# Transformer forward pass: recurrent mixing, product-key experts, two attentions, feed-forwards

A Trainium2 kernel in raw Bass, and a series of changes to it. Each change is traced through the code, then its result is given.

SP streams every weight piece of `STREAM` through a four-slot ring in `raw`; ACT copies each piece into `high`, DVE subtracts to form `low`, and PE multiplies with both parts. The stream position of a piece fixes its slot and the counts in `slot_loaded`, `slot_high`, `slot_low` and `slot_done` that its users await. In four query rounds, which also project 20 of the 128 experts early, DVE selects the top keys, and their weights and indices are transposed into `chosen`. DVE then builds one-hot blocks in `h_tok` for four tokens at a time, PE multiplies them into banks 0 to 3, ACT copies 108 expert weights per token to the arena, and DVE weighs the 20 early ones. The remaining experts, both attentions and both feed-forwards follow, each engine in its own program order with semaphores between engines.

## The inputs

The reference program's inputs, by name, type and shape:

~~~text
x: float32 [1, 256, 1024]
norm1_g: float32 [1, 1024]
w_in: float32 [1, 1024, 7168]
conv_a_w: float32 [1, 4, 1024]
conv_a_b: float32 [1, 1024]
w_a: float32 [1, 8, 128, 128]
b_a: float32 [1, 1024]
w_x: float32 [1, 8, 128, 128]
b_x: float32 [1, 1024]
lru_lambda: float32 [1, 1024]
conv_b_w: float32 [1, 3, 1024]
w_out: float32 [1, 1024, 1024]
norm2_g: float32 [1, 1024]
peer_wq: float32 [1, 1024, 2048]
peer_subkeys: float32 [1, 8, 2, 128, 128]
peer_u: float32 [1, 16384, 1024]
peer_v: float32 [1, 16384, 1024]
final_g: float32 [1024]
positions_2: int32 [1, 256]
diff_w_qkv_2: float32 [1, 1024, 3072]
diff_lambda_q1_2: float32 [1, 64]
diff_lambda_k1_2: float32 [1, 64]
diff_lambda_q2_2: float32 [1, 64]
diff_lambda_k2_2: float32 [1, 64]
diff_subln_g_2: float32 [1, 128]
diff_w_o_2: float32 [1, 1024, 1024]
fox_w_in_2: float32 [1, 1024, 3088]
fox_b_f_2: float32 [1, 16]
fox_w_o_2: float32 [1, 1024, 1024]
mla_w_down_2: float32 [0, 1024, 672]
mla_q_norm_g_2: float32 [0, 384]
mla_kv_norm_g_2: float32 [0, 256]
mla_w_uq_2: float32 [0, 384, 1536]
mla_w_ukv_2: float32 [0, 256, 2048]
mla_w_o_2: float32 [0, 1024, 1024]
moba_w_qkv_2: float32 [0, 1024, 3072]
moba_w_o_2: float32 [0, 1024, 1024]
ffn_w_in_2: float32 [2, 1024, 5632]
ffn_conv_w_2: float32 [2, 3, 2816]
ffn_conv_b_2: float32 [2, 2816]
ffn_w_out_2: float32 [2, 2816, 1024]
ln1_g_2: float32 [2, 1024]
ln1_b_2: float32 [2, 1024]
ln2_g_2: float32 [2, 1024]
ln2_b_2: float32 [2, 1024]
~~~

## The kernel

This version passes the check below. Parts that the changes do not touch are left out, as marked.

~~~python
import math
from contextlib import ExitStack
import numpy as np
import concourse.bass as bass
from concourse import mybir
F32 = mybir.dt.float32
F32R = mybir.dt.float32r
I32 = mybir.dt.int32
U32 = mybir.dt.uint32
ALU = mybir.AluOpType
ACT = mybir.ActivationFunctionType
AX = mybir.AxisListType
SEQ, D = 256, 1024
PARTS = 128
TB = SEQ // PARTS
KC = D // PARTS
HALF = 512
EPS_RMS, EPS_LN = 1e-6, 1e-5
MIX_GROUPS = 7
HEADS, NKEYS, TOPK = 8, 128, 16
D_FF = 2816
FF_CHUNKS = D_FF // PARTS
ALPHA = 4 ** 0.25
LAMBDA_INIT = 0.8 - 0.6 * math.exp(0.0)
SCALE = 64 ** -0.5
MASKED = -1e30
GELU_C, GELU_A = math.sqrt(2.0 / math.pi), 0.044715
TWO_PI_PARTS = (6.28125, 0.0019350051879882812, 3.019916050561733e-07)
ROUND = 1.5 * 2.0 ** 23
G1, CA, CAB, BA, BX, LAM, CB, G2, SP4, NSP4, HBA, HBX = 0, 1, 5, 6, 7, 8, 9, 12, 13, 14, 15, 16
NP = 17
IDENT, PERM, IOTA, FREQ, HSEL = 0, 128, 256, 384, 385
NCONST = 401
EARLY_OF_ROUND = (4, 4, 4, 8)
EARLY = sum(EARLY_OF_ROUND)
LATE = NKEYS - EARLY
ARENA = 32768
class Chain:
    def __init__(self, eng, sem):
        self.eng, self.sem, self.base, self.n = eng, sem, 0, 0
        self.it, self.per = None, 0
    def enter(self, it, per, rounds_before=0):
        self.it, self.per = it, per
        self.start, self.first = self.base + self.n, rounds_before
        self.base, self.n = self.start, 0
    def leave(self, rounds):
        assert self.n == self.per, (self.n, self.per)
        self.base, self.n, self.it = self.start + rounds * self.per, 0, None
    def step(self, ins):
        ins.then_inc(self.sem, 1)
        self.n += 1
        return ins
    def wait(self):
        if self.it is None:
            self.eng.wait_ge(self.sem, self.base + self.n)
        else:
            self.eng.wait_ge(self.sem, (self.it - self.first) * self.per + (self.base + self.n))
    def link(self, ins):
        self.step(ins)
        self.wait()
STREAM = [("mix", 8 * KC), ("mix_out", KC), ("query", 16), ("expert", NKEYS + LATE),
          ("diff_v", KC), ("diff_qk", 16), ("diff_out", KC), ("ffn0", 3 * FF_CHUNKS),
          ("fox_v", KC), ("fox_f", 1), ("fox_qk", 16), ("fox_out", KC), ("ffn1", 3 * FF_CHUNKS)]
TOTAL = sum(n for _, n in STREAM)
RING = 4
def start_of(phase):
    count = 0
    for name, n in STREAM:
        if name == phase:
            return count
        count += n
    raise KeyError(phase)
class Piece:
    def __init__(self, phase, k, it=0, per=0):
        assert per % RING == 0 or isinstance(it, int)
        self.n = (start_of(phase) if phase else 0) + k
        self.it, self.per = it, per
        if isinstance(it, int):
            self.n, self.it, self.per = self.n + it * per, 0, 0
    @property
    def slot(self):
        return self.n % RING
    @property
    def before(self):
        return self.n // RING if isinstance(self.it, int) else self.it * (self.per // RING) + self.n // RING
    @property
    def count(self):
        return self.n // RING + 1 if isinstance(self.it, int) else self.it * (self.per // RING) + (self.n // RING + 1)
    @property
    def loads(self):
        return 16 * self.count if isinstance(self.it, int) else self.it * (16 * self.per // RING) + 16 * (self.n // RING + 1)
    def later(self, k):
        p = Piece(None, 0)
        p.n, p.it, p.per = self.n + k, self.it, self.per
        return p
def piece_u(j, it=0):
    return Piece("expert", j if j < 3 else 2 * j - 2, it, 8)
def piece_v(j, it=0):
    return Piece("expert", 2 * j + 3, it, 8) if j < LATE - 3 else Piece("expert", j + LATE, it, 4)
def piece_gate(l, n, it=0):
    return Piece(f"ffn{l}", 3 * n - 1 if n else 0, it, 12)
def piece_up(l, n, it=0):
    return Piece(f"ffn{l}", 3 * n if n else 1, it, 12)
def piece_out(l, n, it=0):
    return Piece(f"ffn{l}", 3 * n + 4 if n < FF_CHUNKS - 1 else 3 * n + 2, it, 12)
def build(nc, x, w_mix, w_gate, w_out, w_query, keys, u_tab, v_tab, diff_qk, diff_v, diff_out,
# ... lines 107 to 109 left out
    with ctx:
        def sb(name, shape, dt=F32):
            return ctx.enter_context(nc.sbuf_tensor(name, shape, dt))
        def sem(name):
            return ctx.enter_context(nc.semaphore(name))
# ... lines 115 to 128 left out
        ps = ctx.enter_context(nc.psum_tensor("ps", [PARTS, 8 * HALF], F32))
        def bank(b, lo=0, n=HALF):
            return ps[:, b * HALF + lo:b * HALF + lo + n]
        def cols(t, p, lo=0, n=D):
            return t[:, p.slot * D + lo:p.slot * D + lo + n]
        def part(lo, n):
            return arena[:, lo:lo + n]
        def at(t, start, n):
            return t[:, bass.ds(start, n)]
        def chunk_of(t, k):
            return t[:, k * SEQ:(k + 1) * SEQ]
        def weights_of(token, j, j_end):
            return arena[:, :].rearrange("p (j t) -> p j t", t=SEQ)[:, j:j_end, bass.ds(token, 4)].rearrange("p j t -> p t j")
        def coefficients(j, it):
            return coef[j % 2] if j < LATE else at(arena, it * (4 * SEQ) + j * SEQ, SEQ)
        def scattered(g):
            return bank(g).rearrange("p (t j) -> p t j", t=4)
        def turned_part(t, n):
            return t[:, :].rearrange("p (c t) -> p c t", c=KC)[:, 4 * (n % 2):4 * (n % 2) + 4, n // 2 * PARTS:(n // 2 + 1) * PARTS]
        ident = consts[:, IDENT:IDENT + PARTS]
        perm = consts[:, PERM:PERM + PARTS]
        iota = consts[:, IOTA:IOTA + PARTS]
        freq = consts[:, FREQ:FREQ + 1]
        head_sel = consts[:, HSEL:HSEL + 16]
        one_hot = [h_tok[:, 512 * n:512 * n + 512] for n in range(2)]
        one_hot_w = [h_tok[:, 1024 + 512 * n:1536 + 512 * n] for n in range(2)]
        coef = [h_tok[:, SEQ * n:SEQ * n + SEQ] for n in range(2)]
        chosen = raw[:, (RING - 1) * D:(RING - 1) * D + 3 * SEQ]
        tmp = part(18944, TB * D)
        rows = part(20992, 2 * D)
        mask = part(23040, 512)
        ones256 = part(23552, SEQ)
        ones = part(23552, PARTS)
        rope = part(23808, 2 * SEQ)
        h_back = part(24320, TB * D)
        angles = part(26368, 2 * SEQ)
        turns = part(26880, SEQ)
        lambdas = part(27136, 4 * 64)
        lam_prod = part(27392, 128)
        M_OUT = 0
# ... lines 169 to 218 left out
        slot_loaded, slot_high, slot_low, slot_done = (
            [sem(f"slot_{what}{s}") for s in range(RING)] for what in ("loaded", "high", "low", "done"))
        x_loaded, consts_loaded, small_loaded = sem("x_loaded"), sem("consts_loaded"), sem("small_loaded")
        keys_loaded, rows_loaded, pos_loaded = sem("keys_loaded"), sem("rows_loaded"), sem("pos_loaded")
        stored, bias_loaded, mask_loaded = sem("stored"), sem("bias_loaded"), sem("mask_loaded")
        h_kept, h_back_loaded = sem("h_kept"), sem("h_back_loaded")
        turned_high, xc_high, merged_high, coef_high = (
            sem(n) for n in ("turned_high", "xc_high", "merged_high", "coef_high"))
        xc_low, merged_low, coef_low = (sem(n) for n in ("xc_low", "merged_low", "coef_low"))
        dve_steps, act_steps = sem("dve_steps"), sem("act_steps")
        pool_ready = sem("pool_ready")
        h_ready, sumsq_ready, var_ready, rstd_ready = (sem(n) for n in ("h_ready", "sumsq_ready", "var_ready", "rstd_ready"))
        normed, turned, xT_ready = sem("normed"), sem("turned"), sem("xT_ready")
        lam_neg, lam_exp, params_ready = sem("lam_neg"), sem("lam_exp"), sem("params_ready")
        pst_ready, xc_ready, vb_ready, cv_done = (sem(n) for n in ("pst_ready", "xc_ready", "vb_ready", "cv_done"))
        bb_used, sq_ready, inner_ready, tg_ready = (sem(n) for n in ("bb_used", "sq_ready", "inner_ready", "tg_ready"))
        ga_used, tm_ready, tm_used, ri_ready = (sem(n) for n in ("ga_used", "tm_ready", "tm_used", "ri_ready"))
        tt_ready, decay_ready, m_ready, root_ready = (sem(n) for n in ("tt_ready", "decay_ready", "m_ready", "root_ready"))
        merged_ready = sem("merged_ready")
        q_ready, score_done, sc_ready, sc_used = (sem(n) for n in ("q_ready", "score_done", "sc_ready", "sc_used"))
        shifted_ready, exp_ready, sel_ready, sel_turned, chosen_ready = (
            sem(n) for n in ("shifted_ready", "exp_ready", "sel_ready", "sel_turned", "chosen_ready"))
        one_hots_ready, scat_done, w_written = sem("one_hots_ready"), sem("scat_done"), sem("w_written")
        gelu_ready, coef_ready = sem("gelu_ready"), sem("coef_ready")
        xf_ready, early_done, early_gelu, early_weighed = (
            sem(n) for n in ("xf_ready", "early_done", "early_gelu", "early_weighed"))
        early_loaded = [sem(f"early_loaded{n}") for n in range(4)]
        angle_ready, rope_ready, lamdot_ready, lamexp_ready = (
            sem(n) for n in ("angle_ready", "rope_ready", "lamdot_ready", "lamexp_ready"))
        att_sems = []
        for kind in ("diff", "fox"):
            att_sems.append({n: sem(f"{kind}_{n}") for n in (
                "v_ready", "qk_ready", "rotated", "rope_done", "scores_done", "max_ready", "probs_ready",
                "mixed_ready", "turned", "turned_ready", "pv_done", "osq_ready", "ovar_ready",
                "orstd_ready", "o_ready", "masked")})
# ... lines 254 to 256 left out
        def rounds(eng, n, body):
            body(0)
            with eng.Fori(1, n) as it:
                body(it)
        def opening(it):
            return isinstance(it, int) and it == 0
        def following(it, e):
            return (it, 1) if e == 0 else (it + 1, 0)
        def all_pairs(eng, body, n=4, chain=None, steps=0, last_steps=0):
            body(0, 0)
            body(0, 1)
            with eng.Fori(1, n - 1) as it:
                if chain:
                    chain.enter(it, steps, 1)
# ... lines 271 to 276 left out
        def expert_steps(eng, step):
            step(0, 0)
            with eng.Fori(0, (LATE - 4) // 4) as it:
                for j in range(1, 5):
                    step(j, it)
            step(LATE - 3, 0)
            with eng.Fori(0, EARLY // 4) as it:
                for j in range(LATE - 2, LATE + 2):
                    step(j, it)
            for j in range(NKEYS - 2, NKEYS):
                step(j, 0)
# ... lines 288 to 299 left out
        def _(sp):
            def load(p, src, n=D):
                if not (isinstance(p.before, int) and p.before == 0):
                    sp.wait_ge(slot_low[p.slot], p.before)
                sp.dma_start(cols(raw, p, 0, n), src).then_inc(slot_loaded[p.slot], 16)
            def pick(t, i):
                return t[i] if isinstance(i, int) else t[bass.ds(i, 1)].rearrange("o p n -> (o p) n")
            def mix_round(c):
                for g in range(MIX_GROUPS):
                    load(Piece("mix", g, c, 8), pick(w_mix[g], c))
                load(Piece("mix", 7, c, 8), pick(w_gate, c), 2 * PARTS)
            rounds(sp, KC, mix_round)
            sp.dma_start(keysT, keys).then_inc(keys_loaded, 16)
            for k in range(KC):
                load(Piece("mix_out", k), w_out[k])
            p = 0
            for it, early in enumerate(EARLY_OF_ROUND):
                for q in range(4 * it, 4 * it + 4):
                    load(Piece("query", q), w_query[q])
                if it == 3:
                    for j in range(3):
                        load(piece_u(j), u_tab[j])
                if it == 0:
                    sp.wait_ge(merged_ready, KC)
                for p in range(p, p + early):
                    if p >= 4:
                        sp.wait_ge(early_done, p - 3)
                    sp.dma_start(early_u[p % 4], u_tab[LATE + p]).then_inc(early_loaded[p % 4], 16)
                p += 1
                if it == 0:
                    sp.wait_ge(h_ready, TB)
                    sp.dma_start(h_saved, h_tok[:, :]).then_inc(h_kept, 16)
            sp.wait_ge(one_hots_ready, SEQ // 4)
            def expert_step(j, it):
                if j == NKEYS - 2:
                    sp.wait_ge(coef_low, LATE)
                    sp.wait_ge(h_kept, 16)
                    sp.dma_start(h_back, h_saved).then_inc(h_back_loaded, 16)
                    sp.dma_start(rope[:, 0:SEQ].bitcast(I32), positions_in.partition_broadcast(PARTS)).then_inc(pos_loaded, 16)
                    sp.dma_start(mask, mask_in).then_inc(mask_loaded, 16)
                load(piece_v(j, it), pick(v_tab, it * 4 + j))
                if j < LATE - 3:
                    load(piece_u(j + 3, it), pick(u_tab, it * 4 + (j + 3)))
            expert_steps(sp, expert_step)
            def attention_weights(kind, v_src, qk_src, out_src):
                for k in range(KC):
                    load(Piece(f"{kind}_v", k), v_src[k])
                if kind == "fox":
                    load(Piece("fox_f", 0), fox_f)
                with sp.Fori(0, 4) as it:
                    for n in range(4):
                        load(Piece(f"{kind}_qk", n, it, 4), pick(qk_src, it * 4 + n))
                for k in range(KC):
                    load(Piece(f"{kind}_out", k), out_src[k])
            def ffn_weights(l):
                def step(n, it):
                    if n < FF_CHUNKS - 1:
                        load(piece_gate(l, n + 1, it), pick(ffn_in[l], it * 8 + (2 * n + 2)))
                        load(piece_up(l, n + 1, it), pick(ffn_in[l], it * 8 + (2 * n + 3)))
                    load(piece_out(l, n, it), pick(ffn_out[l], it * 4 + n))
                load(piece_gate(l, 0), ffn_in[l][0])
                load(piece_up(l, 0), ffn_in[l][1])
                ffn_steps(sp, step)
            attention_weights("diff", diff_v, diff_qk, diff_out)
            ffn_weights(0)
            attention_weights("fox", fox_v, fox_qk, fox_out)
            ffn_weights(1)
            for b in range(TB):
                sp.wait_ge(normed, 6 * TB + b + 1)
                sp.dma_start(out[:, b, :], h_tok[:, b * D:(b + 1) * D]).then_inc(stored, 16)
            sp.wait_ge(stored, 16 * TB)
        @block.gpsimd
        def _(pool):
            pool.memset(stats[:, :], -0.5).then_inc(pool_ready, 1)
            def inverse_roots(first, last):
                for n in range(TB * first, TB * last):
                    b = slice(n % TB, n % TB + 1)
                    pool.wait_ge(var_ready, n + 1)
                    pool.tensor_tensor(rstd[:, b], var[:, b], halfpow[:, b], ALU.pow).then_inc(rstd_ready, 1)
# ... lines 379 to 387 left out
        def _(a):
# ... lines 389 to 395 left out
            def load_rows(first, n):
                for r in range(n):
                    a.dma_start(rows[:, r * D:(r + 1) * D], rows_in[first + r:first + r + 1, :].partition_broadcast(PARTS)
                                ).then_inc(rows_loaded, 16)
            def sum_squares(k, centred):
                for b in range(TB):
                    if k >= 1:
                        a.wait_ge(h_ready, TB * (k - 1) + b + 1)
                    bias = negmean[:, b:b + 1] if centred else 0.0
                    a.activation(tmp[:, b * D:(b + 1) * D], h_tok[:, b * D:(b + 1) * D], ACT.Square,
                                 bias=bias, accum_out=sumsq[:, b:b + 1]).then_inc(sumsq_ready, 1)
            def take_high(p, n=D):
                a.wait_ge(slot_loaded[p.slot], p.loads)
                if not (isinstance(p.before, int) and p.before == 0):
                    a.wait_ge(slot_done[p.slot], p.before)
                a.activation(cols(high, p, 0, n), cols(raw, p, 0, n), ACT.Copy).then_inc(slot_high[p.slot], 1)
            def ahead(p, n=D):
                if p.n + RING < TOTAL:
                    take_high(p.later(RING), n)
# ... lines 415 to 432 left out
            a.wait_ge(lam_neg, 1)
            a.activation(part(mx + 4200, KC), part(mx + 4200, KC), ACT.Exp, scale=-1.0).then_inc(lam_exp, 1)
            a.wait_ge(lamdot_ready, 1)
            a.activation(lam2, lam2, ACT.Exp).then_inc(lamexp_ready, 1)
            def take_root(n):
                a.wait_ge(m_ready, n)
                a.activation(root, msq, ACT.Sqrt).then_inc(root_ready, 1)
            def mix_round(c):
# ... lines 441 to 444 left out
                if later:
                    take_root(c)
                    a.wait_ge(cv_done, c)
                a.activation(vb_sb, bank(1, 0, SEQ), ACT.Copy).then_inc(vb_ready, 1)
                a.wait_ge(xc_ready, c + 1)
                if later:
                    a.wait_ge(slot_done[3], piece[7].later(-8).count)
                a.activation(chunk_of(yh, 0), xc, ACT.Copy).then_inc(xc_high, 1)
                ahead(piece[3], 2 * PARTS)
                ahead(piece[4])
# ... lines 455 to 458 left out
                a.wait_ge(inner_ready, c + 1)
                a.activation(tg, inner, ACT.Tanh, scale=GELU_C).then_inc(tg_ready, 1)
                ahead(piece[6])
                if later:
                    a.wait_ge(tm_used, c)
                a.activation(tm, bank(4), ACT.Tanh, scale=0.5).then_inc(tm_ready, 1)
                ahead(piece[7])
                a.wait_ge(pst_ready, c + 1)
                if later:
                    a.wait_ge(merged_ready, c)
                a.activation(tr, bank(5, 0, SEQ), ACT.Tanh, scale=0.5, bias=pst[:, HBA:HBA + 1])
                a.activation(ti, bank(5, SEQ, SEQ), ACT.Tanh, scale=0.5, bias=pst[:, HBX:HBX + 1]).then_inc(ri_ready, 1)
                a.wait_ge(ri_ready, c + 1)
                a.activation(tt, tr, ACT.Tanh, scale=pst[:, SP4:SP4 + 1], bias=pst[:, SP4:SP4 + 1]).then_inc(tt_ready, 1)
                a.activation(decay, tr, ACT.Exp, scale=pst[:, NSP4:NSP4 + 1],
                             bias=pst[:, NSP4:NSP4 + 1]).then_inc(decay_ready, 1)
            rounds(a, KC, mix_round)
            for c in range(KC):
                if c == KC - 1:
                    take_root(KC)
                a.wait_ge(merged_ready, c + 1)
                a.activation(chunk_of(xh, c), part(M_OUT + c * SEQ, SEQ), ACT.Copy).then_inc(merged_high, 1)
            for c in range(KC):
                ahead(Piece("mix_out", c))
# ... lines 483 to 485 left out
            for it in range(4):
                for q in range(4):
                    p = Piece("query", 4 * it + q)
                    a.wait_ge(slot_done[p.slot], p.count)
                    if it >= 1:
                        a.wait_ge(score_done, it)
                    a.activation(qs[:, q * SEQ:(q + 1) * SEQ], bank(4 + q, 0, SEQ), ACT.Copy).then_inc(q_ready, 1)
                    if 4 * it + q < 15:
                        ahead(p)
# ... lines 495 to 497 left out
                for b in range(TB):
                    ins = a.activation(sc[it % 2][:, b * HALF:(b + 1) * HALF], bank(2 * (it % 2) + b), ACT.Copy)
                ins.then_inc(sc_ready, 1)
                for early in range(early, early + EARLY_OF_ROUND[it]):
                    a.wait_ge(early_done, early + 1)
                    a.activation(part((LATE + early) * SEQ, SEQ), bank(4 + early % 4, 0, SEQ), ACT.Gelu_apprx_tanh
                                 ).then_inc(early_gelu, 1)
                early += 1
            a.wait_ge(shifted_ready, 1)
            a.activation(sel[:, 0:SEQ], sel[:, 0:SEQ], ACT.Exp).then_inc(exp_ready, 1)
            for b in range(2):
                a.wait_ge(sel_turned, b + 1)
                n = (2 - b) * SEQ
                a.activation(chosen[:, b * HALF:b * HALF + n], bank(b, 0, n), ACT.Copy).then_inc(chosen_ready, 1)
            with a.Fori(0, SEQ // 16) as it:
                for g in range(4):
                    a.wait_ge(scat_done, it * 4 + (g + 1))
                    a.activation(weights_of(it * 16 + 4 * g, 0, LATE), scattered(g)[:, :, 0:LATE], ACT.Copy).then_inc(w_written, 1)
            def gelu_block(j, it=0, first=False):
                p = piece_u(j, it)
                a.wait_ge(slot_done[p.slot], p.count)
                if not first:
                    a.wait_ge(coef_low, it * 4 + (j - 1))
                a.activation(coef[j % 2], bank(4 + j % 4, 0, SEQ), ACT.Gelu_apprx_tanh).then_inc(gelu_ready, 1)
            def coef_high_part(j, it=0, first=False):
                if j < LATE:
                    a.wait_ge(coef_ready, it * 4 + (j + 1))
                if not first:
                    p = piece_v(j - 2, it)
                    a.wait_ge(slot_done[p.slot], p.count)
                a.activation(chunk_of(yh, j % 2), coefficients(j, it), ACT.Copy).then_inc(coef_high, 1)
            def expert_step(j, it):
                if j + 2 < LATE:
                    gelu_block(j + 2, it)
                ahead(piece_v(j, it))
                if j + 2 < NKEYS:
                    coef_high_part(j + 2, it)
                if j + 3 < LATE:
                    ahead(piece_u(j + 3, it))
            a.wait_ge(scat_done, SEQ // 4)
            gelu_block(0, first=True)
            gelu_block(1, first=True)
            take_high(piece_v(0))
            coef_high_part(0, first=True)
            coef_high_part(1, first=True)
            for j in range(3):
                ahead(piece_u(j))
            expert_steps(a, expert_step)
            load_rows(0, 1)
            a.dma_start(fbias[0:16, :], forget_bias_in).then_inc(bias_loaded, 16)
            sum_squares(2, False)
            evacuate_turned(2)
            load_rows(1, 2)
            a.wait_ge(angle_ready, 1)
            a.activation(rope, angles, ACT.Sin).then_inc(rope_ready, 1)
            def attention(kind, s):
                for k in range(KC):
                    ahead(Piece(f"{kind}_v", k))
                for b in range(4):
                    ins = a.activation(v_tok[:, b * HALF:(b + 1) * HALF], bank(b), ACT.Copy)
                ins.then_inc(s["v_ready"], 1)
                if kind == "fox":
                    ahead(Piece("fox_f", 0))
                    a.wait_ge(fz_ready, 1)
                    a.activation(fz_e, fz_e, ACT.Exp, scale=-1.0).then_inc(fexp_ready, 1)
                def qk_out(it, e):
                    k_piece = Piece(f"{kind}_qk", 2 * e + 1, it, 4)
                    a.wait_ge(slot_done[k_piece.slot], k_piece.count)
                    if not opening(it):
                        a.wait_ge(s["rope_done" if kind == "diff" else "scores_done"], it * 2 + (e - 1))
                    a.activation(qk[e], bank(4), ACT.Copy).then_inc(s["qk_ready"], 1)
                def pair(it, e, last=False):
                    n1 = it * 2 + (e + 1)
                    for n in range(2):
# ... lines 572 to 580 left out
                    if kind == "diff":
                        a.activation(pT[:, 0:384], bank(6, 0, 384), ACT.Copy).then_inc(s["turned_ready"], 1)
                        a.wait_ge(s["pv_done"], n1)
                        for b in range(TB):
# ... lines 585 to 592 left out
            def output(kind, k_turn):
                evacuate_turned(k_turn)
                for k in range(KC):
                    ahead(Piece(f"{kind}_out", k))
            def ffn(l):
                s = ffn_sems[l]
                def hidden(n, it=0, first=False):
                    ahead(piece_gate(l, n, it))
                    a.wait_ge(s["conv_ready"], it * 4 + (n + 1))
# ... lines 602 to 604 left out
                    if not first:
                        p = piece_out(l, n - 2, it)
                        a.wait_ge(slot_done[p.slot], p.count)
                    a.activation(chunk_of(yh, n % 2), hid[n % 2], ACT.Copy).then_inc(s["hid_high"], 1)
                def step(n, it):
                    if n + 1 < FF_CHUNKS:
                        hidden(n + 1, it, first=(opening(it) and n == 0))
                    ahead(piece_out(l, n, it))
# ... lines 613 to 631 left out
        def _(pe):
            def turn(k, src, norm=None):
                for n in range(4):
                    t = n // 2
                    if norm is not None:
                        pe.wait_ge(normed, TB * norm + t + 1)
                    for i in range(4):
                        c = 4 * (n % 2) + i
                        ins = pe.transpose(bank(n, i * PARTS, PARTS), src[:, t * D + c * PARTS:t * D + (c + 1) * PARTS], ident)
                    ins.then_inc(turned, 1)
            def products(dst, left, right, start, stop):
                pe.matmul(dst, left[1], right[0], start=start, stop=False)
                pe.matmul(dst, left[0], right[1], start=False, stop=False)
                return pe.matmul(dst, left[0], right[0], start=False, stop=stop)
            def project_in(p, dst):
                pe.wait_ge(slot_low[p.slot], p.count)
                for k in range(KC):
                    ins = products(dst, (cols(high, p, k * PARTS, PARTS), cols(low, p, k * PARTS, PARTS)),
                                   (chunk_of(xh, k), chunk_of(xl, k)), k == 0, k == KC - 1)
                ins.then_inc(slot_done[p.slot], 1)
            def project_out(p, src_high, src_low, k, first, last):
                pe.wait_ge(slot_low[p.slot], p.count)
                for t in range(TB):
# ... lines 655 to 691 left out
            for it in range(4):
# ... lines 693 to 698 left out
                for q in range(4):
                    pe.wait_ge(q_ready, 4 * it + q + 1)
                    for t in range(TB):
                        ins = pe.matmul(bank(2 * (it % 2) + t, q * PARTS, PARTS),
                                        qs[:, q * SEQ + t * PARTS:q * SEQ + (t + 1) * PARTS],
                                        keysT[:, (4 * it + q) * PARTS:(4 * it + q + 1) * PARTS], start=True, stop=True)
                ins.then_inc(score_done, 1)
                if it == 0:
# ... lines 707 to 716 left out
            for j in range(3):
                if j == 0:
                    pe.wait_ge(early_gelu, EARLY)
                project_in(piece_u(j), bank(4 + j, 0, SEQ))
            pe.wait_ge(sel_ready, 1)
            for n in range(3):
                for t in range(TB):
                    ins = pe.transpose(bank(n // 2, (n % 2) * SEQ + t * PARTS, PARTS),
                                       sel[:, n * SEQ + t * PARTS:n * SEQ + (t + 1) * PARTS], ident)
                if n != 0:
                    ins.then_inc(sel_turned, 1)
            def scatter_round(it):
                for g in range(4):
                    pe.wait_ge(one_hots_ready, it * 4 + (g + 1))
                    if not opening(it):
                        pe.wait_ge(early_weighed, it * 4 + (g - 3))
                    for u in range(4):
                        ins = pe.matmul(bank(g, u * PARTS, PARTS), one_hot[g % 2][:, u * PARTS:(u + 1) * PARTS],
                                        one_hot_w[g % 2][:, u * PARTS:(u + 1) * PARTS], start=True, stop=True)
                    ins.then_inc(scat_done, 1)
            rounds(pe, SEQ // 16, scatter_round)
            def expert_step(j, it):
                pe.wait_ge(coef_low, it * 4 + (j + 1))
                project_out(piece_v(j, it), chunk_of(yh, j % 2), chunk_of(yl, j % 2), 0,
                            first=(opening(it) and j == 0), last=(j == NKEYS - 1))
                if j + 3 < LATE:
                    if not (opening(it) and j == 0):
                        pe.wait_ge(gelu_ready, it * 4 + j)
                    project_in(piece_u(j + 3, it), bank(4 + (j + 3) % 4, 0, SEQ))
            pe.wait_ge(early_weighed, SEQ // 4)
            expert_steps(pe, expert_step)
            turn(2, h_tok, 2)
            def attention(kind, s, k_turn):
# ... lines 750 to 754 left out
                def project(it, e, n):
                    project_in(Piece(f"{kind}_qk", 2 * e + n, it, 4), bank(4, n * SEQ, SEQ))
                def rotate(it, e):
                    pe.wait_ge(s["qk_ready"], it * 2 + (e + 1))
                    pe.matmul(bank(5), perm, qk[e], start=True, stop=True).then_inc(s["rotated"], 1)
                def pair(it, e, last=False):
                    n1 = it * 2 + (e + 1)
                    src = (qkr if kind == "diff" else qk)[e]
# ... lines 763 to 827 left out
                def gate_and_up(n, it=0):
                    project_in(piece_gate(l, n, it), bank(4 + 2 * (n % 2), 0, SEQ))
                    project_in(piece_up(l, n, it), bank(5 + 2 * (n % 2), 0, SEQ))
                def step(n, it):
                    if n + 1 < FF_CHUNKS:
                        if not (opening(it) and n == 0):
                            pe.wait_ge(s["hid_ready"], it * 4 + n)
                        gate_and_up(n + 1, it)
                    pe.wait_ge(s["hid_low"], it * 4 + (n + 1))
                    project_out(piece_out(l, n, it), chunk_of(yh, n % 2), chunk_of(yl, n % 2), 0,
                                first=(opening(it) and n == 0), last=(n == FF_CHUNKS - 1))
# ... lines 839 to 846 left out
        def _(v):
            chain = Chain(v, dve_steps)
            link = chain.link
            def take_low(p, n=D):
                v.wait_ge(slot_high[p.slot], p.count)
                v.tensor_tensor(cols(low, p, 0, n), cols(raw, p, 0, n), cols(high, p, 0, n).bitcast(F32), ALU.subtract
                                ).then_inc(slot_low[p.slot], 1)
            def ahead(p, n=D):
                if p.n + RING < TOTAL:
                    take_low(p.later(RING), n)
            def low_of(dst, src, src_high):
                return v.tensor_tensor(dst, src, src_high.bitcast(F32), ALU.subtract)
# ... lines 859 to 881 left out
            def variance(k, b, eps):
                v.wait_ge(sumsq_ready, TB * k + b + 1)
                v.tensor_scalar(var[:, b:b + 1], sumsq[:, b:b + 1], 1.0 / D, eps, ALU.mult, ALU.add).then_inc(var_ready, 1)
            def tile(t, b):
                return t[:, b * D:(b + 1) * D]
            def rms(k):
                for b in range(TB):
                    variance(k, b, EPS_RMS)
                for b in range(TB):
                    v.wait_ge(rstd_ready, TB * k + b + 1)
                    v.tensor_scalar(tile(tmp, b), tile(h_tok, b), rstd[:, b:b + 1], None, ALU.mult).then_inc(normed, 1)
            def layer_norm(k, last):
                v.wait_ge(slot_done[last.slot], last.count)
                for b in range(TB):
                    for n in (2 * b, 2 * b + 1):
# ... lines 897 to 941 left out
            def finish(c, n):
                v.wait_ge(root_ready, n)
                v.wait_ge(decay_ready, n)
                link(v.tensor_tensor(ix, ix, root, ALU.mult))
                link(v.tensor_tensor_scan(msq, decay, ix, 0.0, ALU.mult, ALU.add))
                link(v.tensor_tensor(gate_a, gate_a, msq, ALU.mult))
                v.scalar_tensor_tensor(out=at(arena, c, SEQ), in0=gate_a, scalar=0.5, in1=gate_b,
                                       op0=ALU.mult, op1=ALU.add).then_inc(merged_ready, 1)
            def mix_round(c):
                later = not isinstance(c, int)
                if later:
                    v.wait_ge(decay_ready, c)
                v.tensor_copy(pst, at(params, c * NP, NP)).then_inc(pst_ready, 1)
                v.wait_ge(pst_ready, c + 1)
                piece = [Piece("mix", g, c, 8) for g in range(8)]
# ... lines 957 to 1010 left out
            def merged_low_part(c):
                v.wait_ge(merged_high, c + 1)
                low_of(chunk_of(xl, c), part(M_OUT + c * SEQ, SEQ), chunk_of(xh, c)).then_inc(merged_low, 1)
# ... lines 1014 to 1019 left out
            last = Piece("mix_out", KC - 1)
            v.wait_ge(slot_done[last.slot], last.count)
            for b in range(TB):
                for n in (2 * b, 2 * b + 1):
# ... lines 1024 to 1032 left out
            for it in range(4):
# ... lines 1034 to 1037 left out
                def scores(b, q):
                    return sc[it % 2][:, b * HALF + q * PARTS:b * HALF + (q + 1) * PARTS]
                def places(t, b, q, n):
                    return t[:, (b * 4 + q) * 16 + 8 * n:(b * 4 + q) * 16 + 8 * n + 8]
# ... lines 1042 to 1063 left out
                def cd(t, m):
                    return t[:, m * 256:(m + 1) * 256]
                def bp(t, m, n):
                    return t[:, m * 16 + 8 * n:m * 16 + 8 * n + 8]
# ... lines 1068 to 1083 left out
                def chosen_of(n):
                    return sel3[:, n, :, heads].rearrange("p b (h k) -> p b h k", h=2)
# ... lines 1086 to 1090 left out
                for n, (by, op) in enumerate(((4, ALU.logical_shift_right), (15, ALU.bitwise_and))):
# ... lines 1092 to 1096 left out
                    link(v.tensor_tensor(e4, d3.unsqueeze(3).to_broadcast([PARTS, 4, 16, 16]),
                                         iota[:, 0:16].unsqueeze(1).unsqueeze(1).to_broadcast([PARTS, 4, 16, 16]), ALU.is_equal))
                    link(v.tensor_tensor(e4, e4, i4[:, :, n, :].unsqueeze(2).to_broadcast([PARTS, 4, 16, 16]), ALU.mult))
                    for b in range(TB):
                        ins = v.tensor_reduce(chosen_of(1 + n)[:, b], e4[:, 2 * b:2 * b + 2], AX.X, ALU.add)
                    chain.step(ins)
            v.wait_ge(exp_ready, 1)
            w3 = sel[:, 0:SEQ].rearrange("p (g k) -> p g k", k=16)
            s16 = expsum[:, 0:16]
            link(v.tensor_reduce(s16, w3, AX.X, ALU.add))
            link(v.reciprocal(s16, s16))
            chain.wait()
            v.tensor_tensor(w3, w3, s16.unsqueeze(2).to_broadcast([PARTS, 16, 16]), ALU.mult).then_inc(sel_ready, 1)
            v.wait_ge(chosen_ready, 2)
            v.wait_ge(h_kept, 16)
            weight, sel_i, sel_j = (chosen[:, n * SEQ:(n + 1) * SEQ] for n in range(3))
            iota4 = iota.unsqueeze(1).to_broadcast([PARTS, 4, PARTS])
            def weigh_early(n, token, g):
                v.wait_ge(w_written, n)
                w = weights_of(token, LATE, NKEYS)
                v.tensor_tensor(w, w, scattered(g)[:, :, LATE:], ALU.mult).then_inc(early_weighed, 1)
            def one_hot_round(it):
                for g in range(4):
                    if not (opening(it) and g < 2):
                        v.wait_ge(scat_done, it * 4 + (g - 1))
                    v.tensor_tensor(one_hot[g % 2].rearrange("p (t i) -> p t i", t=4),
                                    at(sel_i, it * 16 + 4 * g, 4).unsqueeze(2).to_broadcast([PARTS, 4, PARTS]),
                                    iota4, ALU.is_equal)
                    for u in range(4):
                        ins = v.tensor_scalar(one_hot_w[g % 2][:, u * PARTS:(u + 1) * PARTS], iota,
                                              at(sel_j, it * 16 + (4 * g + u), 1), at(weight, it * 16 + (4 * g + u), 1),
                                              ALU.is_equal, ALU.mult)
                    ins.then_inc(one_hots_ready, 1)
                    if not (opening(it) and g == 0):
                        weigh_early(it * 4 + g, it * 16 + (4 * g - 4), (g - 1) % 4)
            rounds(v, SEQ // 16, one_hot_round)
            weigh_early(SEQ // 4, SEQ - 4, 3)
            def weigh(j, it=0):
                v.wait_ge(gelu_ready, it * 4 + (j + 1))
                v.tensor_tensor(coef[j % 2], coef[j % 2], at(arena, it * 4 * SEQ + j * SEQ, SEQ), ALU.mult).then_inc(coef_ready, 1)
            def coef_low_part(j, it=0):
                v.wait_ge(coef_high, it * 4 + (j + 1))
                low_of(chunk_of(yl, j % 2), coefficients(j, it), chunk_of(yh, j % 2)).then_inc(coef_low, 1)
            def expert_step(j, it):
                if j + 2 < LATE:
                    weigh(j + 2, it)
                ahead(piece_v(j, it))
                if j + 2 < NKEYS:
                    coef_low_part(j + 2, it)
                if j + 3 < LATE:
                    ahead(piece_u(j + 3, it))
            weigh(0)
            weigh(1)
            take_low(piece_v(0))
            coef_low_part(0)
            coef_low_part(1)
            for j in range(3):
                ahead(piece_u(j))
            expert_steps(v, expert_step)
            v.wait_ge(h_back_loaded, 16)
            for b in range(TB):
                for n in (2 * b, 2 * b + 1):
                    cs = slice(n * HALF, (n + 1) * HALF)
                    ins = v.tensor_tensor(h_tok[:, cs], h_back[:, cs], bank(n), ALU.add)
                ins.then_inc(h_ready, 1)
            for b in range(TB):
                variance(2, b, EPS_RMS)
            v.wait_ge(rows_loaded, 16)
            for b in range(TB):
# ... lines 1166 to 1183 left out
            def attention(kind, s):
# ... lines 1185 to 1207 left out
                def rotary(it, e):
                    v.wait_ge(s["rotated"], it * 2 + (e + 1))
                    if not opening(it):
                        v.wait_ge(s["scores_done"], it * 2 + (e - 1))
                    three = lambda t: t.rearrange("p (n t) -> p n t", n=2)
                    v.tensor_tensor(three(rot), three(bank(5)), rope2[1], ALU.mult)
                    link(v.tensor_tensor(three(qkr[e]), three(qk[e]), rope2[0], ALU.mult))
                    v.tensor_tensor(qkr[e], qkr[e], rot, ALU.add).then_inc(s["rope_done"], 1)
                def pair(it, e, last=False):
                    n1 = it * 2 + (e + 1)
                    v.wait_ge(s["scores_done"], n1)
# ... lines 1219 to 1284 left out
                def step(n, it):
                    if n + 1 < FF_CHUNKS:
                        hidden(n + 1, it)
                    ahead(piece_out(l, n, it))
                hidden(0)
                ffn_steps(v, step, chain, 3)
            def output(kind, k_turn):
                evacuate_turned(k_turn)
                for k in range(KC):
                    ahead(Piece(f"{kind}_out", k))
# ... lines 1295 to 1307 left out
def _in_pieces(w):
    n = w.shape[1] // PARTS
    return w.reshape(KC, PARTS, n, PARTS).transpose(2, 1, 0, 3).reshape(n, PARTS, D)
def _by_feature(v):
    v = v.reshape(-1, v.shape[-1] // PARTS, PARTS)
    return v.transpose(2, 1, 0)
# ... lines 1314 to 1328 left out
def _causal_mask():
    q, k = np.arange(PARTS)[:, None], np.arange(SEQ)[None]
    return np.concatenate([np.where(k <= q + b * PARTS, 0.0, MASKED) for b in range(TB)], 1).astype(np.float32)
def kernel(**inputs):
# ... lines 1333 to 1346 left out
    def qk_pieces(w):
        p = _in_pieces(w[:, :2 * D])
        return p.reshape(2, 8, PARTS, D).transpose(1, 0, 2, 3).reshape(16, PARTS, D)
# ... lines 1350 to 1383 left out
    args = [nc.dram_tensor(k, v.shape, mybir.dt.from_np(v.dtype), kind="ExternalInput").ap() for k, v in arrays.items()]
    out = nc.dram_tensor("out", (PARTS, TB, D), F32, kind="ExternalOutput").ap()
    h_saved = nc.dram_tensor("h_saved", (PARTS, TB * D), F32, kind="Internal").ap()
# ... lines 1387 to 1391 left out
~~~

## The check

Each version is built for the chip and then run in the instruction-level simulator with its race detector on. The run must end, and the outputs must be finite and agree with the reference within bounds. A version can fail by a data race (a PSUM bank conflict among them), a semaphore race, a deadlock, NaN or inf, wrong values, a read of memory that it has not written, or a refusal by the build. The simulator fills memory that was never written with NaN and refuses most reads of bytes that still belong to an earlier tile.

## Change 1, to the kernel above

~~~diff
--- before.py
+++ after.py
@@ -316,9 +316,6 @@
             for it, early in enumerate(EARLY_OF_ROUND):
                 for q in range(4 * it, 4 * it + 4):
                     load(Piece("query", q), w_query[q])
-                if it == 3:
-                    for j in range(3):
-                        load(piece_u(j), u_tab[j])
                 if it == 0:
                     sp.wait_ge(merged_ready, KC)
                 for p in range(p, p + early):
@@ -329,6 +326,8 @@
                 if it == 0:
                     sp.wait_ge(h_ready, TB)
                     sp.dma_start(h_saved, h_tok[:, :]).then_inc(h_kept, 16)
+            for j in range(3):
+                load(piece_u(j), u_tab[j])
             sp.wait_ge(one_hots_ready, SEQ // 4)
             def expert_step(j, it):
                 if j == NKEYS - 2:
~~~

The SP loads of `piece_u(0)` to `piece_u(2)` move from inside the last query round to after all rounds, behind the `early_u` loads. Two things are to be checked: whether SP's last `early_done` waits can be met before ACT's `ahead` on the last queries needs those `slot_loaded` counts, and whether each ring slot still receives its pieces in the order that `p.loads` and `p.before` assume.

Query 12 is stream piece 84, so in round 3 with `q` at 0 ACT's `ahead(p)` is `take_high` of piece 88, which is `piece_u(0)` in slot 0. It waits for `slot_loaded[0]` at 16 * 23 = 368, and the pieces up to 84 give 352. The missing load now follows SP's early loop, where `p` runs to 19 and `sp.wait_ge(early_done, p - 3)` asks for 16. Early block 15 lies in bank 4 + 15 % 4 = 7. ACT reads that bank first as query 15 and only afterwards through `Gelu_apprx_tanh`, so PE can fill it only after ACT's copy of query 15. That copy stands behind the blocked `take_high`.

The ring order is intact: slots 0 to 2 still receive pieces 84 to 86 before 88 to 90, with `p.before` at 22.

The circle is at the first place. ACT waits for SP's load, SP waits for PE's `early_done`, and PE needs `q_ready` at 14 to score query 13 while ACT has given 13. No engine can move.

Verdict: it deadlocks.

Result: the version deadlocked.

~~~text
DeadlockException: Deadlock detected!
simulate(): machine quiescent with 32 timeline(s) still parked — deadlock:
  Core 0: ACT waits for SP, SP waits for PE, PE waits for ACT.
  The program has branches, so an instruction said to be still to come may never run.
  Core 0: ACT is stuck at I-1199 (EventSemaphore, just before kernel.py:410): slot_loaded0 (Sem100) is 352 and must be >= 368. SP I-212 (DMACopy, kernel.py:304) wou
~~~

## Change 2, to the kernel above

~~~diff
--- before.py
+++ after.py
@@ -153,7 +153,9 @@
         one_hot = [h_tok[:, 512 * n:512 * n + 512] for n in range(2)]
         one_hot_w = [h_tok[:, 1024 + 512 * n:1536 + 512 * n] for n in range(2)]
         coef = [h_tok[:, SEQ * n:SEQ * n + SEQ] for n in range(2)]
-        chosen = raw[:, (RING - 1) * D:(RING - 1) * D + 3 * SEQ]
+        chosen = raw[:, 2 * D:2 * D + 3 * SEQ]
+        minus_weight = raw[:, 2 * D + 3 * SEQ:3 * D]
+        distance = [ps[:, 7 * HALF + PARTS * n:7 * HALF + PARTS * (n + 1)] for n in range(2)]
         tmp = part(18944, TB * D)
         rows = part(20992, 2 * D)
         mask = part(23040, 512)
~~~

The change moves `chosen` from the last ring slot of `raw` to slot 2 and names two views not yet used, `minus_weight` and `distance`. Two things are to be checked: whether every read of `piece_u(2)` in `raw` slot 2 precedes ACT's copies into `chosen`, and whether the next load into that slot, `piece_u(4)`, stays behind the last DVE read of `chosen` through `one_hots_ready`.

`piece_u(2)` is stream piece 90, slot 2, count 23. ACT reads it from `raw` in `take_high`; DVE reads it in `take_low` after `slot_high[2]` reaches 23 and then raises `slot_low[2]` to 23. PE's `project_in(piece_u(2), ...)` waits for that 23, and in PE's program the transposes that raise `sel_turned` come after it. ACT's copies into `chosen` wait for `sel_turned` 1 and 2, so both reads of the slot have ended before the first copy.

`chosen` takes columns 2048 to 2815 of `raw`, inside slot 2. Behind `sp.wait_ge(one_hots_ready, SEQ // 4)` SP loads pieces 91, 92, 93 and 94 into slots 3, 0, 1 and 2; piece 94 is `piece_u(4)`. DVE raises `one_hots_ready` once per group, 16 * 4 = 64 times, on the last `tensor_scalar` that reads `sel_j` and `weight`. DVE's queue is strict FIFO, as the Trainium skill's PSUM page states, and `weigh_early` reads only the arena and PSUM. At 64 every read of `chosen` is over.

Verdict: it passes the check.

Result: the version passed the check.

## Change 3, on top of change 2

~~~diff
--- before.py
+++ after.py
@@ -240,7 +240,8 @@
         q_ready, score_done, sc_ready, sc_used = (sem(n) for n in ("q_ready", "score_done", "sc_ready", "sc_used"))
         shifted_ready, exp_ready, sel_ready, sel_turned, chosen_ready = (
             sem(n) for n in ("shifted_ready", "exp_ready", "sel_ready", "sel_turned", "chosen_ready"))
-        one_hots_ready, scat_done, w_written = sem("one_hots_ready"), sem("scat_done"), sem("w_written")
+        one_hots_ready, act_one_hots_ready = sem("one_hots_ready"), sem("act_one_hots_ready")
+        distance_ready, scat_done, w_written = sem("distance_ready"), sem("scat_done"), sem("w_written")
         gelu_ready, coef_ready = sem("gelu_ready"), sem("coef_ready")
         xf_ready, early_done, early_gelu, early_weighed = (
             sem(n) for n in ("xf_ready", "early_done", "early_gelu", "early_weighed"))
@@ -331,7 +332,6 @@
                 if it == 0:
                     sp.wait_ge(h_ready, TB)
                     sp.dma_start(h_saved, h_tok[:, :]).then_inc(h_kept, 16)
-            sp.wait_ge(one_hots_ready, SEQ // 4)
             def expert_step(j, it):
                 if j == NKEYS - 2:
                     sp.wait_ge(coef_low, LATE)
@@ -342,6 +342,9 @@
                 load(piece_v(j, it), pick(v_tab, it * 4 + j))
                 if j < LATE - 3:
                     load(piece_u(j + 3, it), pick(u_tab, it * 4 + (j + 3)))
+                if opening(it) and j == 0:
+                    sp.wait_ge(one_hots_ready, SEQ // 4)
+                    sp.wait_ge(act_one_hots_ready, SEQ // 4)
             expert_steps(sp, expert_step)
             def attention_weights(kind, v_src, qk_src, out_src):
                 for k in range(KC):
@@ -511,10 +514,29 @@
                 a.wait_ge(sel_turned, b + 1)
                 n = (2 - b) * SEQ
                 a.activation(chosen[:, b * HALF:b * HALF + n], bank(b, 0, n), ACT.Copy).then_inc(chosen_ready, 1)
-            with a.Fori(0, SEQ // 16) as it:
+            v0, u0 = piece_v(0), piece_u(0)
+            a.activation(minus_weight, bank(0, 0, SEQ), ACT.Copy, scale=-1.0).then_inc(chosen_ready, 1)
+            take_high(v0)
+            ahead(u0)
+            a.wait_ge(chosen_ready, 3)
+            def act_one_hot(token, g, n):
+                a.activation(distance[g % 2], iota, ACT.Abs, scale=-1.0, bias=at(chosen, token + (2 * SEQ + 3), 1)
+                             ).then_inc(distance_ready, 1)
+                a.wait_ge(distance_ready, n)
+                a.activation(one_hot_w[g % 2][:, 3 * PARTS:], distance[g % 2], ACT.Relu,
+                             scale=at(minus_weight, token + 3, 1), bias=at(chosen, token + 3, 1)).then_inc(act_one_hots_ready, 1)
+            def scatter_round(it, last=False):
                 for g in range(4):
                     a.wait_ge(scat_done, it * 4 + (g + 1))
                     a.activation(weights_of(it * 16 + 4 * g, 0, LATE), scattered(g)[:, :, 0:LATE], ACT.Copy).then_inc(w_written, 1)
+                    if not (last and g >= 2):
+                        act_one_hot(it * 16 + (4 * g + 8), g, it * 4 + (g + 3))
+            a.wait_ge(h_kept, 16)
+            for g in range(2):
+                act_one_hot(4 * g, g, g + 1)
+            with a.Fori(0, SEQ // 16 - 1) as it:
+                scatter_round(it)
+            scatter_round(SEQ // 16 - 1, last=True)
             def gelu_block(j, it=0, first=False):
                 p = piece_u(j, it)
                 a.wait_ge(slot_done[p.slot], p.count)
@@ -539,10 +561,9 @@
             a.wait_ge(scat_done, SEQ // 4)
             gelu_block(0, first=True)
             gelu_block(1, first=True)
-            take_high(piece_v(0))
             coef_high_part(0, first=True)
             coef_high_part(1, first=True)
-            for j in range(3):
+            for j in (1, 2):
                 ahead(piece_u(j))
             expert_steps(a, expert_step)
             load_rows(0, 1)
@@ -730,6 +751,7 @@
             def scatter_round(it):
                 for g in range(4):
                     pe.wait_ge(one_hots_ready, it * 4 + (g + 1))
+                    pe.wait_ge(act_one_hots_ready, it * 4 + (g + 1))
                     if not opening(it):
                         pe.wait_ge(early_weighed, it * 4 + (g - 3))
                     for u in range(4):
@@ -1109,6 +1131,8 @@
             link(v.reciprocal(s16, s16))
             chain.wait()
             v.tensor_tensor(w3, w3, s16.unsqueeze(2).to_broadcast([PARTS, 16, 16]), ALU.mult).then_inc(sel_ready, 1)
+            take_low(piece_v(0))
+            ahead(piece_u(0))
             v.wait_ge(chosen_ready, 2)
             v.wait_ge(h_kept, 16)
             weight, sel_i, sel_j = (chosen[:, n * SEQ:(n + 1) * SEQ] for n in range(3))
@@ -1124,15 +1148,16 @@
                     v.tensor_tensor(one_hot[g % 2].rearrange("p (t i) -> p t i", t=4),
                                     at(sel_i, it * 16 + 4 * g, 4).unsqueeze(2).to_broadcast([PARTS, 4, PARTS]),
                                     iota4, ALU.is_equal)
-                    for u in range(4):
+                    for u in range(3):
                         ins = v.tensor_scalar(one_hot_w[g % 2][:, u * PARTS:(u + 1) * PARTS], iota,
                                               at(sel_j, it * 16 + (4 * g + u), 1), at(weight, it * 16 + (4 * g + u), 1),
                                               ALU.is_equal, ALU.mult)
                     ins.then_inc(one_hots_ready, 1)
-                    if not (opening(it) and g == 0):
-                        weigh_early(it * 4 + g, it * 16 + (4 * g - 4), (g - 1) % 4)
+                    if not (opening(it) and g < 2):
+                        weigh_early(it * 4 + (g - 1), it * 16 + (4 * g - 8), (g - 2) % 4)
             rounds(v, SEQ // 16, one_hot_round)
-            weigh_early(SEQ // 4, SEQ - 4, 3)
+            for n in (SEQ // 4 - 1, SEQ // 4):
+                weigh_early(n, 4 * n - 4, (n - 1) % 4)
             def weigh(j, it=0):
                 v.wait_ge(gelu_ready, it * 4 + (j + 1))
                 v.tensor_tensor(coef[j % 2], coef[j % 2], at(arena, it * 4 * SEQ + j * SEQ, SEQ), ALU.mult).then_inc(coef_ready, 1)
@@ -1142,17 +1167,19 @@
             def expert_step(j, it):
                 if j + 2 < LATE:
                     weigh(j + 2, it)
-                ahead(piece_v(j, it))
+                if j < LATE - 2:
+                    ahead(piece_v(j, it))
                 if j + 2 < NKEYS:
                     coef_low_part(j + 2, it)
+                if j >= LATE - 2:
+                    ahead(piece_v(j, it))
                 if j + 3 < LATE:
                     ahead(piece_u(j + 3, it))
             weigh(0)
             weigh(1)
-            take_low(piece_v(0))
             coef_low_part(0)
             coef_low_part(1)
-            for j in range(3):
+            for j in (1, 2):
                 ahead(piece_u(j))
             expert_steps(v, expert_step)
             v.wait_ge(h_back_loaded, 16)
~~~

ACT takes over every fourth block of `one_hot_w`, `weigh_early` lags one group more, and `piece_v(0)` and `piece_u(3)` are loaded and split before the scatter. Two things are to be checked: whether `act_one_hot` yields the exact weighted one-hot and rewrites a block only after its `scat_done`, and whether no load overwrites `chosen` or `minus_weight` before `one_hots_ready` and `act_one_hots_ready` are complete.

`act_one_hot` writes |`sel_j` - `iota`| for `token + 3` into `distance`, waits for `distance_ready`, then takes Relu of weight - weight * distance. Softmax weights are not negative, and the affine is one fused multiply-add (the Trainium skill, ScalarE: Activation LUTs), so distance 0 gives the weight, 1 gives exactly 0, and more is clamped. Group k + 2 follows the wait for `scat_done` k + 1, so PE has finished with group k in that half. Two blocks ahead of the loop, 60 inside it and two in the last round make 64. `weigh_early` at group k serves group k - 2; PE's group k asks for `early_weighed` k - 3.

`chosen` and `minus_weight` fill slot 2. Step 0 loads pieces 91 and 92 into slots 3 and 0, and each is split once, because the later calls are gone. ACT's `take_high(v0)` precedes its scatter waits, so DVE's `take_low(piece_v(0))` is released. Piece 93 goes to slot 1. Piece 94 is the first into slot 2, behind `one_hots_ready` and `act_one_hots_ready` at 64, raised by the last readers of both views. `distance` lies in bank 7, which PE next writes in expert step 0, behind `early_weighed` 64 and so after ACT's last Relu. From step `LATE - 2` on, DVE's `coef_low_part(j + 2, it)` waits for `coef_high` j + 3, for which ACT needs no DVE split later than those of earlier steps.

Verdict: it passes the check.

Result: the version passed the check.

## Change 4, on top of change 3

~~~diff
--- before.py
+++ after.py
@@ -553,9 +553,12 @@
             def expert_step(j, it):
                 if j + 2 < LATE:
                     gelu_block(j + 2, it)
-                ahead(piece_v(j, it))
+                if j < LATE - 2:
+                    ahead(piece_v(j, it))
                 if j + 2 < NKEYS:
                     coef_high_part(j + 2, it)
+                if j >= LATE - 2:
+                    ahead(piece_v(j, it))
                 if j + 3 < LATE:
                     ahead(piece_u(j + 3, it))
             a.wait_ge(scat_done, SEQ // 4)
@@ -1148,16 +1151,15 @@
                     v.tensor_tensor(one_hot[g % 2].rearrange("p (t i) -> p t i", t=4),
                                     at(sel_i, it * 16 + 4 * g, 4).unsqueeze(2).to_broadcast([PARTS, 4, PARTS]),
                                     iota4, ALU.is_equal)
-                    for u in range(3):
+                    for u in range(4):
                         ins = v.tensor_scalar(one_hot_w[g % 2][:, u * PARTS:(u + 1) * PARTS], iota,
                                               at(sel_j, it * 16 + (4 * g + u), 1), at(weight, it * 16 + (4 * g + u), 1),
                                               ALU.is_equal, ALU.mult)
                     ins.then_inc(one_hots_ready, 1)
-                    if not (opening(it) and g < 2):
-                        weigh_early(it * 4 + (g - 1), it * 16 + (4 * g - 8), (g - 2) % 4)
+                    if not (opening(it) and g == 0):
+                        weigh_early(it * 4 + g, it * 16 + (4 * g - 4), (g - 1) % 4)
             rounds(v, SEQ // 16, one_hot_round)
-            for n in (SEQ // 4 - 1, SEQ // 4):
-                weigh_early(n, 4 * n - 4, (n - 1) % 4)
+            weigh_early(SEQ // 4, SEQ - 4, 3)
             def weigh(j, it=0):
                 v.wait_ge(gelu_ready, it * 4 + (j + 1))
                 v.tensor_tensor(coef[j % 2], coef[j % 2], at(arena, it * 4 * SEQ + j * SEQ, SEQ), ALU.mult).then_inc(coef_ready, 1)
~~~

DVE again builds all four blocks of `one_hot_w` and weighs the previous group, and ACT's last expert steps run `coef_high_part` before `ahead(piece_v(j, it))`. Two things are to be checked: whether the fourth block of `one_hot_w` has one writer or ordered writers, given ACT's `act_one_hot`, and whether the waits in the reordered ACT steps can be met by PE and DVE.

In the version it starts from, `act_one_hot` writes `one_hot_w[g % 2][:, 3 * PARTS:]`, which for group 0 is columns 1408 to 1535 of `h_tok`. With `for u in range(4)`, DVE's `tensor_scalar` at `u` = 3 writes the same 128 columns. Before group 0 DVE awaits `slot_high` for pieces 91 and 92, `chosen_ready` 2 and `h_kept` 16; the ACT work among these precedes ACT's first `act_one_hot`. For `g < 2` of the opening round DVE skips `scat_done`. ACT awaits `chosen_ready` 3, `h_kept` 16 and `distance_ready` 1, all independent of DVE's group 0. ACT's Relu and DVE's write are therefore unordered, a race in group 0. Both store the weight at `sel_j` and 0 elsewhere, and PE awaits both semaphores, so a chip would read the right block; the rule of ordered writes is broken.

The reordered ACT steps hold. `coef_high_part(j + 2, it)` needs `slot_done` of `piece_v(j)`, for which PE needs `coef_low` j + 1 and a split made in earlier steps; DVE already uses the same order.

Verdict: it fails with a data race.

Result: the version failed with a data race.

~~~text
RaceCondition: Single-core race (core 0)
WRITE(h_tok) without proper synchronization with prior op WRITE(h_tok) which is Activation instruction #275, but this WRITE is only synchronized with Activation instructions through #273.
Prior Instruction I-1254 : ACT Activation wait:S[distance_ready]>=1 out=[dt.float32@h_tok_set+1408:[[2048, 128], [1, 128]]] in=[dt.float32@ps_set+3584:[[4096, 128], [1, 128]], dt.float32@raw_set+2051:[[4096, 128], [1, 1]], dt.float32@raw_set+2819:[[4096, 128], [1, 1]], 0] func=ActivationFunctionType.Relu  update:S[act_one_hots_ready]++1
[cut]
~~~

## Change 5, to the kernel above

~~~diff
--- before.py
+++ after.py
@@ -1122,15 +1122,16 @@
                     v.tensor_tensor(one_hot[g % 2].rearrange("p (t i) -> p t i", t=4),
                                     at(sel_i, it * 16 + 4 * g, 4).unsqueeze(2).to_broadcast([PARTS, 4, PARTS]),
                                     iota4, ALU.is_equal)
-                    for u in range(4):
+                    for u in range(3):
                         ins = v.tensor_scalar(one_hot_w[g % 2][:, u * PARTS:(u + 1) * PARTS], iota,
                                               at(sel_j, it * 16 + (4 * g + u), 1), at(weight, it * 16 + (4 * g + u), 1),
                                               ALU.is_equal, ALU.mult)
                     ins.then_inc(one_hots_ready, 1)
-                    if not (opening(it) and g == 0):
-                        weigh_early(it * 4 + g, it * 16 + (4 * g - 4), (g - 1) % 4)
+                    if not (opening(it) and g < 2):
+                        weigh_early(it * 4 + (g - 1), it * 16 + (4 * g - 8), (g - 2) % 4)
             rounds(v, SEQ // 16, one_hot_round)
-            weigh_early(SEQ // 4, SEQ - 4, 3)
+            for n in (SEQ // 4 - 1, SEQ // 4):
+                weigh_early(n, 4 * n - 4, (n - 1) % 4)
             def weigh(j, it=0):
                 v.wait_ge(gelu_ready, it * 4 + (j + 1))
                 v.tensor_tensor(coef[j % 2], coef[j % 2], at(arena, it * 4 * SEQ + j * SEQ, SEQ), ALU.mult).then_inc(coef_ready, 1)
~~~

DVE builds three instead of four blocks of `one_hot_w` per group, and `weigh_early` runs one group later, with two calls after the rounds. Two things are to be checked: whether the fourth block of `one_hot_w` is written for each group before PE's `scatter_round` reads it, and whether the shifted `weigh_early` calls match their `w_written` counts, tokens and banks and release PE's `early_weighed` waits.

PE's `scatter_round` loops `for u in range(4)` and reads `one_hot_w[g % 2][:, u * PARTS:(u + 1) * PARTS]`, so `u` = 3 reads columns 384 to 511 of each half, which are columns 1408 to 1535 and 1920 to 2047 of `h_tok`. DVE's loop now stops at `u` = 2, column 383, and that instruction raises `one_hots_ready`, so PE proceeds. The last columns still hold the residual that SP stored with `sp.dma_start(h_saved, h_tok[:, :])`: finite numbers, but no weighted one-hot. PE multiplies token 4k + 3's one-hot by them, and ACT copies the product through `weights_of` into the arena. The expert weights of 64 of the 256 tokens are wrong.

The shifted calls agree with their counts. At group k from 2 on, `weigh_early` takes count k - 1, token 4(k - 2) and bank (k - 2) % 4; the two closing calls take 63 and 64, which makes 64 in all. PE's group k asks for `early_weighed` k - 3, and DVE has given k - 2 before it raises `one_hots_ready` to k + 1. The run ends, with wrong values.

Verdict: it gives wrong values.

Result: the version gave wrong values.

~~~text
output 0 (1, 256, 1024): relative error 8.178e-01 (under 2e-2 is asked for); farthest at (0, 143, 484): 2.359555959701538 for -2.360447883605957
~~~
